# A change to a kernel

A Trainium2 kernel in raw Bass. Each change is traced through the code before it is run; then its result is given, and at the end why.

## The inputs

From the reference program:

~~~python
D_MODEL = 1024
BATCH = 1
SEQ = 512
DEPTH = 1
DEC_BATCH = 8
DEC_SEQ = 4
PAST_LEN = 2048
PAGE_SIZE = 128
HEAD_DIM = 64
POOL_WINDOWS = (2, 4, 8, 16)
POOL_GROUP = D_MODEL // 16
POOL_WIDTH = POOL_GROUP * len(POOL_WINDOWS)
POOL_BUF = max(POOL_WINDOWS) - 1
NSA_HEADS = D_MODEL // 128
NSA_KV_HEADS = 2
NSA_HPG = NSA_HEADS // NSA_KV_HEADS
NSA_WIDTH = NSA_HEADS * HEAD_DIM
KV_WIDTH = 2 * NSA_KV_HEADS * HEAD_DIM
CMP_BLOCK = 32
CMP_STRIDE = 16
SLC_BLOCK = 64
SLC_TOPK = 16
WINDOW = 512
SEL_Q_BLOCK = 32
WIN_Q_BLOCK = 128
MEM_TOKENS = 256
MEM_HEADS = 4
MEM_WIDTH = MEM_HEADS * HEAD_DIM
NUM_BUCKETS = 32
MAX_DISTANCE = 128
N_EXPERTS = 32
TOP_K = 4
D_FF = D_MODEL
SWIGLU_ALPHA = 1.702
SWIGLU_LIMIT = 7.0
MOE_BLOCK = 64
N_BRANCH = 3
EPS = 1e-6
IN_SPLITS = (POOL_WIDTH, NSA_WIDTH, MEM_WIDTH, KV_WIDTH, KV_WIDTH, KV_WIDTH, 3 * NSA_HEADS, N_BRANCH * D_MODEL)
D_IN = sum(IN_SPLITS)
SCALE = HEAD_DIM ** -0.5
kernel_name = "hybrid_pool_nsa_memxattn_moe_step"
~~~

The reference program's inputs, by name, type and shape:

~~~text
x_prompt: float32 [1, 512, 1024]
x_sample: float32 [8, 4, 1024]
cache_cmp_kv: float32 [1, 160, 128, 2, 2, 64]
cache_slc_kv: float32 [1, 160, 128, 2, 2, 64]
cache_win_kv: float32 [1, 8, 512, 2, 2, 64]
cache_mem_kv: float32 [1, 8, 256, 2, 4, 64]
state_pool: float32 [1, 8, 15, 256]
page_table: int32 [8, 16]
mem_prompt: float32 [1, 256, 1024]
rel_bias: float32 [32, 8]
norm1_g: float32 [1, 1024]
w_in: float32 [1, 1024, 4888]
nsa_qk_norm: float32 [1, 4, 64]
mem_qk_norm: float32 [1, 2, 64]
cmp_w: float32 [1, 2, 32, 64, 64]
cmp_pe: float32 [1, 2, 32, 64]
pool_w: float32 [1, 4, 64, 64]
pool_scale: float32 [1, 256]
mem_norm_g: float32 [1, 1024]
w_mem_kv: float32 [1, 1024, 512]
w_up_pool: float32 [1, 256, 1024]
w_up_nsa: float32 [1, 512, 1024]
w_up_mem: float32 [1, 256, 1024]
w_out: float32 [1, 1024, 1024]
norm2_g: float32 [1, 1024]
router_w: float32 [1, 1024, 32]
router_b: float32 [1, 32]
w_gu: float32 [1, 32, 1024, 2048]
b_gu: float32 [1, 32, 2048]
w_down: float32 [1, 32, 1024, 1024]
b_down: float32 [1, 32, 1024]
~~~

## The kernel

This version passes the check below. Parts that the changes do not touch are left out, as marked.

~~~python
import math
from contextlib import ExitStack
import numpy as np
import concourse.bass as bass
from concourse import mybir
F32 = mybir.dt.float32
BF16 = mybir.dt.bfloat16
I32 = mybir.dt.int32
U32 = mybir.dt.uint32
ALU = mybir.AluOpType
ACT = mybir.ActivationFunctionType
AX = mybir.AxisListType.X
D = 1024
NP_TOK = 512
NS = 8
TS = 4
NTOK = NP_TOK + NS * TS
# ... lines 18 to 23 left out
MEM = 256
# ... lines 25 to 31 left out
NCMP_P = NP_TOK // SUB - 1
SHIFTS = NCMP_P + 8 * (NP_TOK // 128 - 1)
# ... lines 34 to 41 left out
HALF = NTOK // 2
# ... lines 43 to 45 left out
OVER = -(-NTOK // SLOTS) - 1
NBLK = (NTOK * TOPK - NE) // SLOTS + NE
# ... lines 48 to 55 left out
def shape_constants():
# ... lines 57 to 61 left out
    def onehot(dist, rows):
        out = np.zeros((rows,) + dist.shape, np.float32)
# ... lines 64 to 66 left out
        if rows > 32:
# ... lines 68 to 110 left out
    inv = np.zeros((128, 2, NP_TOK), np.float32)
    for ch in range(256):
        w = (2, 4, 8, 16)[ch // 64]
        inv[ch % 128, ch // 128] = 1.0 / np.minimum(np.arange(NP_TOK) + 1, w)
# ... lines 115 to 126 left out
def lay_out(a):
# ... lines 128 to 131 left out
    for n, rows in enumerate([f["x_all"][128 * t:128 * t + ROWS[t]] for t in range(NT)] + [f["mem"][0:128], f["mem"][128:256]]):
        turned[n, :, 0:KD * len(rows)] = rows.reshape(len(rows), KD, 128).transpose(2, 1, 0).reshape(128, -1)
# ... lines 134 to 178 left out
    f["cache_mem"] = np.concatenate([mk[:, :, :, 0].transpose(0, 4, 3, 2, 1).reshape(NS, 128, 512),
# ... lines 180 to 191 left out
def build_program(nc, i, o, stop_after=99):
    ctx = ExitStack()
    with ctx:
        of_phase = []
        def sem(name):
            of_phase.append(nc.alloc_semaphore(name=name))
            return of_phase[-1]
        def lasting(name):
            return nc.alloc_semaphore(name=name)
# ... lines 201 to 204 left out
        def scratch(name, shape, dt=F32):
            return nc.dram_tensor(name, shape, dt, kind="Internal").ap()
        arena = ctx.enter_context(nc.sbuf_tensor("arena", [128, 53000], F32))
        psum = ctx.enter_context(nc.psum_tensor("psum", [128, 8, 512], F32))
        cursor = [0]
        def take(*dims, dt=F32):
            n = int(np.prod(dims))
            words = n if dt in (F32, I32, U32) else -(-n // 2)
            at = arena[:, cursor[0]:cursor[0] + words]
# ... lines 214 to 222 left out
        def bank(b, n=1):
            return psum[:, b] if n == 1 else psum[:, b:b + n]
# ... lines 225 to 236 left out
        bias_cmp_p = arena[:, 53000 - 8 * SHIFTS:53000].rearrange("p (h m) -> p h m", h=8)
        w_gb_at = 53000 - 8 * SHIFTS - 6 * KD * 128
        hT = take(KD, NTOK)
        gates = take(NT, 24)
        oT_at = cursor[0]
        oT_nsa = take(4, NTOK)
        oT_mem = take(2, NTOK)
        oT_pool = take(2, NTOK)
        tail_base = cursor[0]
        qT = take(4, NTOK)
        qmT = take(2, NTOK)
        ksT = take(NTOK)
        kwT = take(NTOK)
        kmT = take(2, MEM)
# ... lines 251 to 256 left out
        mT = take(KD, MEM)
# ... lines 258 to 263 left out
        zt = arena[:, oT_at:oT_at + 2 * WTOK].rearrange("p (b n) -> p b n", b=2)
# ... lines 265 to 275 left out
        table = [arena[:, a:a + BIASL] for a in at_words]
        scr_desc = scratch("scr_desc", [8, 128 * BIASL])
# ... lines 278 to 280 left out
        u_prompt = take(2, 16 + NP_TOK)
        u_sample = take(2, NS, 16 + TS)
        sum_a = take(2, 16 + NP_TOK)
        sum_b = take(2, 16 + NP_TOK)
        ssum_a = take(2, NS, 16 + TS)
        ssum_b = take(2, NS, 16 + TS)
        dT = take(2, NTOK)
        inv_count = take(2, NP_TOK)
# ... lines 289 to 301 left out
        scr_gate = scratch("scr_gate", [FILL, 128, NTOK])
        page_row = arena[:, 52424:52552].bitcast(U32)
        page_list = arena[:, 52424:52552].bitcast(I32)
        pe_bias = arena[:, 52552:52554]
        assert early_end <= w_u_at
        s_cw = lasting("s_cw")
        s_pg = sem("s_pg")
        s_ix = sem("s_ix")
        s_sub = [lasting(f"s_sub{n}") for n in range(3)]
        s_subw = [lasting(f"s_subw{n}") for n in range(3)]
# ... lines 312 to 318 left out
        f_w = lasting("f_w")
# ... lines 320 to 349 left out
        s_uo = lasting("s_uo")
# ... lines 351 to 358 left out
        s_tw = lasting("s_tw")
# ... lines 360 to 394 left out
        sub_buf = lambda s: sub_rows[:, s % 3] if s % 3 < 2 else arena[:, third_at:third_at + ROWF]
        page_of = lambda buf, pg: buf[:, PAGE_W * pg:PAGE_W * pg + PAGE_W]
        SP_PAGES, ACT_PAGES, POOL_PAGES = range(0, 7), range(7, 10), range(10, PAGES)
        def load_page(eng, dst, table, s, pg, sem):
            at = PAGES * s + pg
            first = eng.value_load(page_row[0:1, at:at + 1], min_val=0, max_val=n_rows - 128)
            eng.dma_start(dst, i[table][bass.ds(first, 128)]).then_inc(sem, 16)
        def gather_page(pool, dst, table, s, pg, sem):
            at = PAGES * s + pg
            pool.indirect_dma_start(dst, None, i[table], bass.IndirectOffsetOnAxis(page_row[:, at:at + 1], 0)).then_inc(sem, 16)
# ... lines 405 to 410 left out
        with nc.Block() as block:
            @block.sync
            def _(sp):
# ... lines 414 to 432 left out
                for dst, name in ((ident, "c_ident"), (cols[:, 0:5], "c_cols"), (iota32, "c_iota32")):
                    sp.dma_start(dst, i[name]).then_inc(s_const, 16)
# ... lines 435 to 506 left out
            def _(act):
# ... lines 508 to 570 left out
                def pooled(k, h):
# ... lines 572 to 576 left out
                    act.activation(u_prompt[:, k, 16 + HALF:], b[:, 0:NP_TOK - HALF], ACT.Copy).then_inc(s_ue, 1)
                    act.activation(u_sample[:, k, :, 16:], b[:, NP_TOK - HALF:HALF].rearrange("p (s t) -> p s t", t=TS),
                                   ACT.Copy).then_inc(s_ue, 1)
                    act.activation(u_new[:, k], b[:, NP_TOK - HALF:HALF], ACT.Copy).then_inc(s_ue, 1)
# ... lines 581 to 618 left out
            def _(dve):
# ... lines 620 to 691 left out
                W = 16 + NP_TOK
                WS = 16 + TS
                for k in range(2):
# ... lines 695 to 703 left out
                    dve.tensor_tensor(dT[:, k, 0:NP_TOK], a[:, 16:W], u[:, 16:W], ALU.subtract).then_inc(s_dT, 1)
                dve.wait_ge(s_he, 2)
                for k in range(2):
# ... lines 707 to 718 left out
                    dve.tensor_tensor(dT[:, k, NP_TOK:].rearrange("p (s t) -> p s t", t=TS), z_[:, :, 16:WS],
# ... lines 720 to 748 left out
            def _(pe):
# ... lines 750 to 855 left out
                for k in range(2):
                    mm = pe.transpose(bank(2)[0:15, k * 128:k * 128 + 128], u_prompt[:, k, 16 + NP_TOK - 15:], ident)
# ... lines 858 to 882 left out
        sc_m = take(MEM)
# ... lines 884 to 897 left out
        qm_rows = take(2, NS, 32)
# ... lines 899 to 912 left out
        assert cursor[0] <= 53000 - 8 * SHIFTS
        cache_at = lambda r, s: cache[:, (s + 2) % 4] if r == 0 else win_flat if s == 0 else cache[:, s - 1]
        mem_rows = x.rearrange("p n d -> p (n d)")[:, 0:4096].rearrange("p (s c) -> p s c", s=4)
        win_flat = hT.rearrange("p k t -> p (k t)")[:, 0:4096]
        win_rows = win_flat.rearrange("p (s c) -> p s c", s=4)
        spare = x.rearrange("p n d -> p (n d)")[:, 4096:5120]
        o_rows = spare[:, 0:256].rearrange("p (r c) -> p r c", r=2)
        pT_m = spare[:, 256:512].rearrange("p (a n) -> p a n", a=2)
        p_exp = spare[:, 256:512].rearrange("p (r n) -> p r n", r=2)
# ... lines 922 to 934 stand in the diff
            sp.dma_start(dst, i["win_kt"][4 * r + s]).then_inc(s_wl[s], 16)
        SPILL_AT = 4
        OF_SP, OF_ACT, OF_POOL = range(3)
        def owner(r, s, pg):
            if (r, s) in ((1, 2), (1, 3)):
                return (OF_SP, OF_ACT, OF_POOL, OF_POOL if pg // 4 % 2 else OF_SP)[pg % 4]
            if (r, s) in ((0, 2), (1, 1)):
                return (OF_SP, OF_SP, OF_SP, OF_POOL)[pg % 4]
            return (OF_SP, OF_SP, OF_POOL, OF_POOL)[pg % 4]
# ... lines 944 to 947 left out
        def load_selected(eng, r, s, q, who=0):
            for pg in range(4 * q, 4 * q + 4):
                if owner(r, s, pg) == who:
                    load_page(eng, selected_page(r, s, pg), "cache_slc", 4 * r + s, pg, s_cl[r][q])
# ... lines 952 to 958 left out
        gate_scratch = scratch("gate_scratch", [NS * NH * TS, 3])
        s_sc = lasting("s_sc")
        s_gs = sem("s_gs")
        s_gl = lasting("s_gl")
# ... lines 963 to 977 left out
        s_rr, s_qr, s_b3 = sem("s_rr"), sem("s_qr"), lasting("s_b3")
        f_p, f_e, f_s = sem("f_p"), sem("f_e"), sem("f_s")
        fill_out = arena[:, early_end:early_end + FILL * NTOK].rearrange("p (j t) -> p j t", j=FILL)
        kvT = sub_rows[:, 0].rearrange("p (c j g n) -> p c j g n", c=2, j=8, g=2)
        new_rows = arena[:, third_at:third_at + ROWF]
        subs = lambda s: NSUB if s < NS else NP_TOK // SUB
        with nc.Block() as block:
            @block.sync
            def _(sp):
                load_sub(sp, 2, SP_PAGES)
                sp.wait_ge(s_gs, 16 * NS)
                sp.dma_start(gate_rows, gate_scratch.rearrange("(r p) n -> p r n", r=2)).then_inc(s_gl, 16)
                for s in range(3, NS):
                    sp.wait_ge(s_cw_mm, 2 * (s - 2))
# ... lines 992 to 997 stand in the diff
                        for a in range(2):
                            at = 128 * c + 64 * g
                            sp.dma_start(new_rows[0:32].rearrange("p (c j g a d) -> p c j g a d", c=2, j=8, g=2, a=2)[:, c, :, g, a],
                                         out_cp[:, at:at + 64].rearrange("(n j a) d -> n j a d", j=8, a=2)[:, :, a]
                                         ).then_inc(s_subp, 16)
                sp.wait_ge(s_tw, 16 * NH)
                sp.wait_ge(f_s, 16 * FILL)
                sp.wait_ge(s_uo, 32)
                for q in range(4):
                    for s in range(2):
                        load_selected(sp, 0, s, q)
                sp.wait_ge(s_cw_mm, 2 * NS)
                for q in range(4):
                    load_selected(sp, 0, 3, q)
# ... lines 1012 to 1031 left out
            def _(act):
# ... lines 1033 to 1061 left out
                for s in range(NS):
# ... lines 1063 to 1070 left out
                    if s == 0:
# ... lines 1072 to 1074 left out
                        for dst, name in ((oh_cmp, "c_oh_cmp"), (oh_new, "c_oh_new"), (covers[0:NCMP_S], "c_covers"),
                                          (force, "c_force")):
                            act.dma_start(dst, i[name]).then_inc(s_sc, 16)
                        act.dma_start(mask_new, i["c_mask_new"].rearrange("p (r c) -> p r c", r=2)).then_inc(s_sc, 16)
                    if s == 1:
                        act.wait_ge(s_tw, 16 * NH)
                        for dst, name in ((oh_slc, "c_oh_slc"), (oh_win, "c_oh_win"), (bias_win, "c_mask_win")):
                            act.dma_start(dst, i[name]).then_inc(s_sc, 16)
# ... lines 1083 to 1085 left out
                    if 2 <= s < 6:
                        load_memory(act, 0, s - 2)
                    if s == FILL:
                        act.wait_ge(s_spill, 16)
                        for n in range(4):
                            load_window(act, 0, n)
                for q in (0, 2):
                    copy_group(act, cp, 0, q)
                after(NS - 1)
# ... lines 1095 to 1100 stand in the diff
                keys_in(NS)
            @block.vector
            def _(dve):
                link = linked(dve, s_d2, [0])
                dve.tensor_tensor(both_halves, ident[:, 0:64], ident[:, 64:128], ALU.add).then_inc(s_bh, 1)
                dve.wait_ge(s_cw, 48)
                cp = dve.tensor_copy
                def after(s):
                    n = subs(s) - 1
# ... lines 1110 to 1124 left out
                def tables():
                    dve.wait_ge(s_sc, 16 * 12)
                    link(dve.memset(rel_rows, 0.0))
                    for t in range(TS):
                        q = slice(32 * t, 32 * t + 32)
                        dst = rel_rows[q].rearrange("b (s h t) -> b t s h", s=4, t=TS)[:, t]
                        dve.tensor_copy(dst, rel4[q].unsqueeze(1).to_broadcast([32, 4, 8])).then_inc(s_rr, 1)
                    link(dve.memset(q_rows, 0.0))
                    link(dve.memset(qm_rows, 0.0))
                    for g in range(2):
                        q = slice(64 * g, 64 * g + 64)
                        for p in range(4):
                            dst = q_rows[q].rearrange("d s (p g t) -> d g p s t", p=4, g=2)[:, g, p]
                            dve.tensor_copy(dst, qT[q, p, NP_TOK:].rearrange("d (s t) -> d s t", t=TS)).then_inc(s_qr, 1)
                    for mp in range(2):
                        for m2 in range(2):
                            q = slice(64 * m2, 64 * m2 + 64)
                            m = 2 * mp + m2
                            dve.tensor_copy(qm_rows[q, mp, :, 4 * m:4 * m + 4],
                                            qmT[q, mp, NP_TOK:].rearrange("d (s t) -> d s t", t=4)).then_inc(s_qr, 1)
# ... lines 1145 to 1157 left out
            def _(pe):
                def tokens(c):
# ... lines 1160 to 1164 left out
                    rows = new_rows[0:n].rearrange("p (c j g f) -> p c j g f", c=2, j=8, g=2)
                    for q in range(4):
                        if c:
                            pe.wait_ge(s_kv[q], 1)
                        for jj in range(2):
                            for g in range(2):
                                at = 2 * jj + g
                                mm = pe.transpose(bank(q)[:, at * n:(at + 1) * n], rows[:, c, 2 * q + jj, g], ident[0:n, 0:n])
# ... lines 1173 to 1246 left out
        phase_over()
        s_d3 = sem("s_d3")
        d_mx = sem("d_mx")
        d_ex = sem("d_ex")
        d_pn = sem("d_pn")
        d_px = sem("d_px")
        d_nw = sem("d_nw")
        d_pk = sem("d_pk")
        d_sb = sem("d_sb")
# ... lines 1256 to 1262 stand in the diff
        S_ = lambda n: [(n % 2, ("S", n))]
        P_ = lambda r: [(4 + q, ("p", r, q)) for q in range(4)] + [(1, ("pn", r))]
        WP_ = lambda r: [(4, ("w", r)), (5, ("wn", r))]
# ... lines 1266 to 1274 stand in the diff
        bank_of = lambda *name: next(b for b, n_ in use_no if n_ == name)
        def to_fill(pe, b, *name):
            if use_no[b, name]:
                pe.wait_ge(free[b], use_no[b, name])
        def filled(eng, b, *name):
            eng.wait_ge(full[b], use_no[b, name] + 1)
        def emptied(eng, b, *name):
            eng.wait_ge(free[b], use_no[b, name] + 1)
        quarter_of = lambda ap, n: ap.rearrange("p (a v t) -> p v a t", a=n, v=2)[:, 0]
        spare_late = lambda q: oT_nsa[:, 2 * q - 4:2 * q - 2, 0:512].rearrange("p s (b v t) -> p v s b t", b=2, v=2)[:, 0]
        sc_w, pT_w = oT_mem[:, 0, 0:512], oT_mem[:, 1, 0:512]
        with nc.Block() as block:
            @block.sync
            def _(sp):
                for q in range(4):
                    load_selected(sp, 0, 2, q)
                for q in range(4):
# ... lines 1292 to 1310 stand in the diff
                    for s in range(2, 4):
                        gather_selected(pool, 0, s, q)
                for q in range(4):
                    gather_selected(pool, 1, 1, q)
                filled(pool, 3, "wv", 0)
                for q in range(4):
                    gather_selected(pool, 1, 0, q)
                filled(pool, 2, "sv", 0)
                for q in range(4):
# ... lines 1320 to 1322 left out
            def _(act):
                copy = lambda a, b: act.activation(a, b, ACT.Copy)
                for b in (2, 3, 0, 1):
                    filled(act, b, "bias", b)
# ... lines 1327 to 1334 left out
                def memory(r):
                    act.wait_ge(d_mx, max_no(M, r))
                    n = BATCH.index((r, M, 0))
                    exponentials(M, r, sc_m, bank(n % 2)[:, 0:MEM], 3, 4, 1.0).then_inc(free[n % 2], 1)
                def selected(r):
                    act.wait_ge(d_mx, max_no(S, r))
                    exponentials(S, r, scores, scores, 11, 12).then_inc(d_ex, 1)
                    for q in (0, 2):
                        filled(act, 4 + q, "p", r, q)
                        copy(probT[:, 4 * q:4 * q + 4].rearrange("p a n -> p (a n)"), bank(4 + q)).then_inc(free[4 + q], 1)
                def window(r):
                    act.wait_ge(d_mx, max_no(W_, r))
                    exponentials(W_, r, sc_w, sc_w, 16, 17)
                    exponentials(W_, r, new_sc[:, r, 1], new_sc[:, r, 1], 16, 18).then_inc(d_ex, 1)
                def memory_turned(r):
                    filled(act, 6, "m", r)
                    copy(pT_m, bank(6)[:, 0:256].rearrange("p (a n) -> p a n", a=2)).then_inc(free[6], 1)
                def window_turned(r):
                    filled(act, 4, "w", r)
                    copy(pT_w, bank(4)).then_inc(free[4], 1)
                def heads_out(r):
                    filled(act, 6, "o", r)
                    for g in range(2):
                        q = slice(64 * g, 64 * g + 64)
                        rows = bank(6)[q, 0:128].rearrange("d (s p g t) -> d g p s t", s=4, p=4, g=2)[:, g]
                        ins = act.activation(oT_nsa[q, :, NP_TOK + 16 * r:NP_TOK + 16 * r + 16].rearrange("d p (s t) -> d p s t", s=4),
                                             rows, ACT.Copy)
                    ins.then_inc(free[6], 1)
                def memory_out(r):
                    b = bank_of("om", r)
                    filled(act, b, "om", r)
                    for mp in range(2):
                        for m2 in range(2):
                            q = slice(64 * m2, 64 * m2 + 64)
                            rows = bank(b)[q, 128 * mp:128 * mp + 128].rearrange("d (s m t) -> d m s t", s=4, t=4)
                            ins = act.activation(oT_mem[q, mp, NP_TOK + 16 * r:NP_TOK + 16 * r + 16].rearrange("d (s t) -> d s t", s=4),
                                                 rows[:, 2 * mp + m2], ACT.Copy)
                    ins.then_inc(free[b], 1)
                compressed(0)
                compressed(1)
                memory(0)
                window(0)
# ... lines 1377 to 1395 stand in the diff
            @block.vector
            def _(dve):
                link = linked(dve, s_d3, [0])
                filled(dve, 5, "bias", 5)
                dve.tensor_copy(bias_cmp[:, 0:NCMP_S], bank(5)[:, 0:NCMP_S]).then_inc(free[5], 1)
                filled(dve, 6, "bias", 6)
                dve.tensor_tensor(bias_new, mask_new, bank(6)[:, 0:32].unsqueeze(1).to_broadcast([128, 2, 32]),
                                  ALU.add).then_inc(free[6], 1)
                filled(dve, 4, "bias", 4)
# ... lines 1405 to 1410 left out
                def small(r):
                    b = 2 + r
                    filled(dve, b, "small", r)
# ... lines 1414 to 1420 left out
                def importance(r):
                    filled(dve, 4 + r, "c", r)
# ... lines 1423 to 1429 left out
                def choose(r):
                    filled(dve, 7, "im", r)
# ... lines 1432 to 1446 left out
                def first_rows(r):
                    filled(dve, 2 + r, "cv", r)
                    dve.tensor_scalar(o_rows[:, r], bank(2 + r)[:, 0:128], gate_rows[:, r, 0:1], None, ALU.mult).then_inc(free[2 + r], 1)
                def memory_max(r):
                    n = BATCH.index((r, M, 0))
                    filled(dve, n % 2, "S", n)
                    dve.tensor_reduce(stats[:, r, 3:4], bank(n % 2)[:, 0:MEM], AX, ALU.max, negate=True).then_inc(d_mx, 1)
                def memory_rows(r):
                    b = bank_of("mv", r)
                    filled(dve, b, "mv", r)
                    link(dve.reciprocal(stats[:, r, 5:6], stats[:, r, 4:5]))
                    dve.tensor_scalar(om_rows[:, r], bank(b)[:, 0:256], stats[:, r, 5:6], None, ALU.mult).then_inc(free[b], 1)
                def quarter(n):
                    r, _, q = BATCH[n]
                    filled(dve, n % 2, "S", n)
                    sl = scores[:, 512 * q:512 * q + 512]
                    if q == 0:
                        dve.wait_ge(d_sb, r + 1)
                    biased(sl, bank(n % 2), sl, r, 6 + q).then_inc(free[n % 2], 1)
                def selected_max(r):
                    n = BATCH.index((r, S, 3))
                    dve.tensor_copy(scores[:, PAST:], new_sc[:, r, 0]).then_inc(d_nw, 1)
                    emptied(dve, n % 2, "S", n)
                    dve.wait_ge(d_nw, r + 1)
                    dve.tensor_reduce(stats[:, r, 11:12], stats[:, r, 6:11], AX, ALU.min).then_inc(d_mx, 1)
                def window_max(r):
                    n = BATCH.index((r, W_, 0))
                    filled(dve, n % 2, "S", n)
                    biased(sc_w, bank(n % 2), bias_win, r, 14).then_inc(free[n % 2], 1)
                    emptied(dve, n % 2, "S", n)
                    dve.tensor_reduce(stats[:, r, 16:17], stats[:, r, 14:16], AX, ALU.min).then_inc(d_mx, 1)
                def selected_turned(r):
                    for q in (1, 3):
                        filled(dve, 4 + q, "p", r, q)
                        dve.tensor_copy(probT[:, 4 * q:4 * q + 4].rearrange("p a n -> p (a n)"), bank(4 + q)).then_inc(free[4 + q], 1)
                    filled(dve, 1, "pn", r)
                    dve.tensor_copy(probT[0:32, 16], bank(1)[0:32, 0:128]).then_inc(free[1], 1)
                def window_turned(r):
                    filled(dve, 5, "wn", r)
                    dve.tensor_copy(pT_wn[0:32], bank(5)[0:32, 0:128]).then_inc(free[5], 1)
                def selected_rows(r):
                    dve.wait_ge(d_ex, exp_no(S, r))
                    link(dve.reciprocal(stats[:, r, 13:14], stats[:, r, 12:13]))
                    link(dve.tensor_tensor(stats[:, r, 13:14], gate_rows[:, r, 1:2], stats[:, r, 13:14], ALU.mult))
                    filled(dve, 2 + r, "sv", r)
                    emptied(dve, 3 - r, "wv", r)
                    dve.scalar_tensor_tensor(o_rows[:, r], bank(2 + r)[:, 0:128], stats[:, r, 13:14], o_rows[:, r], ALU.mult,
                                             ALU.add).then_inc(free[2 + r], 1)
                def window_rows(r):
                    dve.wait_ge(d_ex, exp_no(W_, r))
# ... lines 1497 to 1499 left out
                    filled(dve, 3 - r, "wv", r)
# ... lines 1501 to 1507 left out
                memory_max(0)
                importance(0)
                importance(1)
                window_max(0)
# ... lines 1512 to 1514 left out
                quarter(2)
                quarter(3)
                window_turned(0)
                quarter(4)
                quarter(5)
                selected_max(0)
                first_rows(1)
                memory_rows(0)
# ... lines 1523 to 1539 stand in the diff
            @block.tensor
# ... lines 1541 to 1546 stand in the diff
                pe.matmul(bank(6)[:, 0:32], rel_rows, oh_new, start=True, stop=True).then_inc(full[6], 1)
                pe.matmul(bank(4), rel_rows, oh_win, start=True, stop=True).then_inc(full[4], 1)
                def small(r):
                    b = 2 + r
                    to_fill(pe, b, "small", r)
                    for s, rows in enumerate(rows_of_seq):
                        pe.matmul(bank(b)[rows, 0:NCMP_S], q_rows[:, 4 * r + s], kcT[:, 4 * r + s, 0:NCMP_S],
                                  start=True, stop=True, tile_position=(0, 32 * s))
                    q4 = q_rows[:, 4 * r:4 * r + 4].rearrange("p s q -> p (s q)")
                    pe.matmul(bank(b)[:, 128:160], q4, ksT[:, NP_TOK:], start=True, stop=True)
                    pe.matmul(bank(b)[:, 160:192], q4, kwT[:, NP_TOK:], start=True, stop=True).then_inc(full[b], 1)
                def score(n):
                    r, kind, q = BATCH[n]
                    b = n % 2
                    for s in range(4):
                        if kind == S:
                            if s == 0:
                                pe.wait_ge(s_cl[r][q], selected_there(r, q, False))
                                pe.wait_ge(s_cs[r][q], selected_there(r, q, True))
                        elif kind == W_:
                            pe.wait_ge(s_wl[s], 16 * (r + 1))
                        else:
                            pe.wait_ge(s_ml[s], 16 * (r + 1))
                    to_fill(pe, b, "S", n)
# ... lines 1571 to 1577 stand in the diff
                            out = bank(b)[rows]
                            if kind == W_:
                                keys = window_of(r)[:, s, 0:512]
                            elif (r, s) == (1, 1) and q >= 2:
                                keys, out = spare_late(q), out.rearrange("p (s b t) -> p s b t", s=2, b=2)
                            else:
                                pages_of = spare_pages if (r, s) == (1, 1) else cache_at(r, s)
                                keys = quarter_of(pages_of[:, 4 * PAGE_W * q:4 * PAGE_W * q + 4 * PAGE_W], 4)
                                out = out.rearrange("p (a t) -> p a t", a=4)
                            mm = pe.matmul(out, q_rows[:, 4 * r + s], keys, start=True, stop=True, tile_position=(0, 32 * s))
                    mm.then_inc(full[b], 1)
# ... lines 1589 to 1592 left out
                def compressed_rows(r):
                    emptied(pe, 4 + r, "c", r)
                    to_fill(pe, 2 + r, "cv", r)
                    for s, rows in enumerate(rows_of_seq):
                        mm = pe.matmul(bank(2 + r)[rows, 0:128], pT_c[0:NCMP_S, r, rows], v_cmp[0:NCMP_S, 4 * r + s],
# ... lines 1598 to 1602 left out
                def turn_memory(r):
                    n = BATCH.index((r, M, 0))
                    emptied(pe, n % 2, "S", n)
                    to_fill(pe, 6, "m", r)
                    for a in range(2):
                        mm = pe.transpose(bank(6)[:, 128 * a:128 * a + 128], sc_m[:, 128 * a:128 * a + 128], ident)
                    mm.then_inc(full[6], 1)
                def memory_rows(r):
                    b = bank_of("mv", r)
                    emptied(pe, 6, "m", r)
# ... lines 1613 to 1619 stand in the diff
                    pe.wait_ge(d_ex, exp_no(S, r))
                    for q in range(4):
                        to_fill(pe, 4 + q, "p", r, q)
                        for a in range(4):
                            at = 128 * (4 * q + a)
                            mm = pe.transpose(bank(4 + q)[:, 128 * a:128 * a + 128], scores[:, at:at + 128], ident)
                        mm.then_inc(full[4 + q], 1)
                    to_fill(pe, 1, "pn", r)
                    pe.transpose(bank(1)[0:32, 0:128], scores[:, PAST:], ident).then_inc(full[1], 1)
                def selected_rows(r):
                    to_fill(pe, 2 + r, "sv", r)
                    for a in range(SUB + 1):
# ... lines 1632 to 1636 left out
                        for s, rows in enumerate(rows_of_seq):
                            lhs, v = (probT[:, a, rows], selected_page(r, s, a)[:, 128:256]) if a < SUB else \
                                     (probT[0:32, 16, rows], v_slc[0:32, 4])
                            mm = pe.matmul(bank(2 + r)[rows, 0:128], lhs, v, start=(a == 0), stop=(a == SUB),
                                           tile_position=(0, 32 * s))
                    mm.then_inc(full[2 + r], 1)
                def turn_window(r):
                    pe.wait_ge(d_ex, exp_no(W_, r))
                    to_fill(pe, 4, "w", r)
                    for a in range(4):
                        mm = pe.transpose(bank(4)[:, 128 * a:128 * a + 128], sc_w[:, 128 * a:128 * a + 128], ident)
                    mm.then_inc(full[4], 1)
                    to_fill(pe, 5, "wn", r)
                    pe.transpose(bank(5)[0:32, 0:128], new_sc[:, r, 1], ident).then_inc(full[5], 1)
                def window_rows(r):
                    emptied(pe, 4, "w", r)
                    emptied(pe, 5, "wn", r)
                    to_fill(pe, 3 - r, "wv", r)
                    for a in range(5):
                        for s, rows in enumerate(rows_of_seq):
                            lhs, v = (pT_w[:, 128 * a:128 * a + 128][:, rows], window_of(r)[:, s, 512 + 128 * a:640 + 128 * a]) if a < 4 else \
                                     (pT_wn[0:32, rows], v_win[0:32, 4])
                            mm = pe.matmul(bank(3 - r)[rows, 0:128], lhs, v, start=(a == 0), stop=(a == 4),
                                           tile_position=(0, 32 * s))
                    mm.then_inc(full[3 - r], 1)
                def turn_rows(r):
                    emptied(pe, 2 + r, "sv", r)
                    to_fill(pe, 6, "o", r)
                    pe.transpose(bank(6)[:, 0:128], o_rows[:, r], ident).then_inc(full[6], 1)
                def turn_memory_rows(r):
                    b = bank_of("om", r)
                    emptied(pe, bank_of("mv", r), "mv", r)
                    to_fill(pe, b, "om", r)
                    for mp in range(2):
                        mm = pe.transpose(bank(b)[:, 128 * mp:128 * mp + 128], om_rows[:, r, 128 * mp:128 * mp + 128], ident)
# ... lines 1672 to 1676 left out
                score(0)
                score(1)
                compressed_rows(0)
                compressed_rows(1)
                score(2)
                score(3)
                turn_memory(0)
                turn_window(0)
                score(4)
                score(5)
# ... lines 1687 to 1706 stand in the diff
        phase_over()
        cursor[0] = phase_base
        RING = 4
        bias_q = take(8, NP_TOK)
        probs = take(RING, 8, 512)
        probT_p = take(2, 2, 512)
        peak = take(2, 8)
        total = take(2, 8)
        scale_of = take(2, 8)
# ... lines 1716 to 1718 left out
        s_x_again = lasting("s_x_again")
        s_hT_again = lasting("s_hT_again")
        g_w = [lasting(f"g_w{n}") for n in range(6)]
        TILES = NP_TOK // 128
        SLC, WIN, CMP, MEMB = range(4)
        GROUPS_P = [(kind, t) for t in reversed(range(TILES)) for kind in (MEMB, CMP, SLC, WIN)]
# ... lines 1725 to 1758 left out
        with nc.Block() as block:
            @block.sync
            def _(sp):
                for p in range(4):
                    for h in (2 * p, 2 * p + 1):
                        sp.dma_start(bias_q[:, h], scr_desc[h][127:127 + 128 * (BIASL - 1)]
                                     .rearrange("(p m) -> p m", p=128)[:, 0:NP_TOK]).then_inc(s_tl[p], 16)
# ... lines 1766 to 1772 left out
            def _(pool):
                for i_q, (n, p) in enumerate(q_steps):
# ... lines 1775 to 1777 left out
                    if kind == MEMB:
                        pool.tensor_tensor(mem_probs(n), mem_probs(n), c[:, 0:4].unsqueeze(2).to_broadcast([128, 4, MEM]),
# ... lines 1780 to 1783 left out
                    else:
                        w = 128 * (t + 1)
                        for g in range(2):
                            rows = probs[:, n % RING, 4 * g + p, 0:w]
                            ins = pool.tensor_scalar(rows, rows, c[:, g:g + 1], None, ALU.mult)
                        ins.then_inc(a_pr, 1)
            @block.scalar
            def _(act):
                copy = lambda a, b, **k: act.activation(a, b, ACT.Copy, **k)
                def turned(j):
                    n, a = v_steps[j]
                    rows = NCMP_P if GROUPS_P[n][0] == CMP else 128
# ... lines 1796 to 1798 left out
                    copy(probT_p[0:rows, j % 2, 0], bank(4)[0:rows]).then_inc(a_ta, 1)
# ... lines 1800 to 1808 left out
                def exponentials(i_q):
# ... lines 1810 to 1821 left out
                    else:
                        w = 128 * (t + 1)
                        for g in range(2):
                            rows = probs[:, n % RING, 4 * g + p, 0:w]
                            act.wait_ge(a_sc, 2 * i_q + g + 1)
                            act.activation(rows, rows, ACT.Exp, bias=top[:, g:g + 1], scale=-1.0,
# ... lines 1828 to 1836 left out
            def _(dve):
                link = linked(dve, s_d4, [0])
                def turned(j):
                    n, a = v_steps[j]
                    rows = NCMP_P if GROUPS_P[n][0] == CMP else 128
# ... lines 1842 to 1844 left out
                    dve.tensor_copy(probT_p[0:rows, j % 2, 1], bank(5)[0:rows]).then_inc(a_td, 1)
# ... lines 1846 to 1899 left out
                        dve.tensor_tensor(c[:, 0:2], tot[:, 0:2], gate[:, 1 + kind, :, p], ALU.mult).then_inc(a_rc, 1)
                for slot in range(SLOTS_P):
                    if (j := turn_at(slot)) is not None:
                        turned(j)
                    if slot < len(q_steps):
                        scores_of(slot, 0)
                    if 0 <= slot - 1 < len(q_steps):
                        scales(slot - 1)
                    if slot < len(q_steps):
# ... lines 1909 to 1914 stand in the diff
                    b = 2 * (i_q % 2)
                    tok = slice(128 * t, 128 * t + 128)
                    if i_q >= 2:
                        if GROUPS_P[q_steps[i_q - 2][0]][0] == MEMB:
                            pe.wait_ge(a_ex, 2 * i_q - 2)
                        else:
                            pe.wait_ge(a_sc, 2 * i_q - 2)
                    halves = [slice(64 * g, 64 * g + 64) for g in range(2)]
                    if kind == MEMB:
                        for mp in range(2):
                            for m2, q in enumerate(halves):
                                mm = pe.matmul(bank(b + m2)[:, 256 * mp:256 * mp + 256], qmT[q, mp, tok], kmT[q, mp],
                                               start=True, stop=True)
                                if mp:
# ... lines 1929 to 1941 left out
                def turn(j):
# ... lines 1943 to 1945 left out
                    for g in range(2):
                        if j:
                            pe.wait_ge((a_ta, a_td)[g], j)
                        for k in range(4):
# ... lines 1950 to 1955 left out
                            rows = NCMP_P if kind == CMP else 128
                            mm = pe.transpose(bank(4 + g)[0:rows, 128 * k:128 * k + 128], src, ident)
                        mm.then_inc(a_tp, 1)
                def values(j):
# ... lines 1960 to 1965 left out
                    if kind == MEMB:
                        for mp in range(2):
                            for a in range(2):
                                for m2 in range(2):
                                    at = 256 + 64 * (2 * mp + m2)
                                    mm = pe.matmul(out_bank(n)[64 * m2:64 * m2 + 64, 128 * mp:128 * mp + 128],
                                                   zm[:, a, at:at + 64], probT_p[:, j % 2, m2, 128 * (2 * mp + a):128 * (2 * mp + a) + 128],
# ... lines 1973 to 2002 left out
        cursor[0] = tail_base
        w_up = take(KD, D)
        w_out = take(KD, D)
        mixT = take(KD, NTOK)
        sig = take(2, NTOK)
        prod = take(2, NTOK)
        top = cursor[0]
        cursor[0] = tail_base
# ... lines 2011 to 2015 left out
        assert cursor[0] <= tail_base + KD * D
# ... lines 2017 to 2019 left out
        before = take(128)
# ... lines 2021 to 2038 left out
        hot_blk = arena[:, w_gb_at:w_gb_at + NT * TOPK * 2 * (NBLK + 1)].rearrange("p (k v b) -> p k v b", v=2, b=NBLK + 1)
# ... lines 2040 to 2054 left out
        z_z, z_w = sem("z_z"), lasting("z_w")
        scr_h = scratch("scr_h", [NTOK, D])
        y_of = scratch("y_of", [4096 + NTOK, D])
        hT_at = oT_at - 120 - KD * NTOK
        ring_at = [hT_at, tail_base + KD * D, tail_base]
        free_at = tail_base + 2 * KD * D
        wide_at = w_gb_at + 4096 - 2 * 4096 - 1024
        end_at = [wide_at, wide_at + 4096, hT_at, hT_at + 4096, free_at]
        last_at = tail_base + KD * D
        ring = [arena[:, at:at + RING_W] for at in ring_at]
        e_in = [lasting(f"e_in{n}") for n in range(WRING)]
        cursor_after = cursor[0]
        cursor[0] = tail_base + 2 * KD * D + KD * NTOK
# ... lines 2068 to 2082 left out
        p_bd = lasting("p_bd")
        p_be = lasting("p_be")
# ... lines 2085 to 2105 left out
        made = lambda u: arena[:, w_gb_at + KD * 128 * (u % 6):w_gb_at + KD * 128 * (u % 6) + NTOK]
# ... lines 2107 to 2119 left out
        with nc.Block() as block:
            @block.sync
            def _(sp):
                sp.dma_start(w_up, i["w_up"].rearrange("(k p) n -> p k n", p=128)).then_inc(g_wu, 16)
                for u in range(6, 24):
# ... lines 2125 to 2130 left out
                    if u == 6:
                        sp.dma_start(w_out, i["w_out"].rearrange("(k p) n -> p k n", p=128)).then_inc(g_wo, 16)
                        for dst, src in ((router_w, i["router_w"].rearrange("(k p) n -> p k n", p=128)),
# ... lines 2134 to 2137 left out
                            sp.dma_start(dst, src).then_inc(g_rc, 16)
# ... lines 2139 to 2205 left out
            def _(dve):
                link = linked(dve, s_d5, [0])
                dve.memset(zeros, 0.0).then_inc(z_z, 1)
                for u in range(24):
# ... lines 2210 to 2213 left out
                    dst = mixT[:, c] if b == 0 else prod[:, s]
                    if b and u >= 2:
                        dve.wait_ge(g_mx, u - 1)
                    dve.tensor_tensor(two(dst), psum[:, 4 * s + 2:4 * s + 4, 0:HALF], two(sig[:, s]), ALU.mult).then_inc(g_pr, 1)
# ... lines 2218 to 2484 left out
        cursor[0] = tail_base + 2 * KD * D + KD * NTOK + GROUPS_E * 256
# ... lines 2486 to 2530 left out
        four = lambda n: arena[:, end_at[n]:end_at[n] + D * CHUNKS[n]].rearrange("p (c n) -> p c n", n=D)
        x_end = lambda n: x[:, n]
        last_rows = lambda n: arena[:, last_at + D * n:last_at + D * n + D]
# ... lines 2534 to 2548 left out
        with nc.Block() as block:
# ... lines 2550 to 2587 left out
            def _(pool):
                def gather(b):
                    pool.tensor_copy(row_from[:, 0:G].unsqueeze(1), slot_from[:, bass.ds(b, 1)]).then_inc(e_ix, 1)
                    pool.wait_ge(e_ix, b)
                    for g in range(G):
                        pool.sem_inc(e_sent, 1)
                        pool.indirect_dma_start(xg[:, g], None, h_quarters, bass.IndirectOffsetOnAxis(row_from[:, g:g + 1], 0),
                                                bounds_check=4 * NTOK - 1, oob_is_err=False).then_inc(e_g, 16)
                for g in range(G):
                    pool.indirect_dma_start(xg[:, g], None, h_quarters, bass.IndirectOffsetOnAxis(slot_from[:, 0, g:g + 1], 0),
                                            bounds_check=4 * NTOK - 1, oob_is_err=False).then_inc(e_g, 16)
# ... lines 2599 to 2602 left out
                with pool.Fori(0, NBLK // 9) as nine:
                    with pool.If(9 * nine < blocks):
                        with pool.Fori(0, 9) as one:
                            b = 9 * nine + one
                            with pool.If(b < blocks):
# ... lines 2608 to 2612 left out
                                for g in range(G):
                                    pool.wait_ge(e_yc, G * b + G + g + 1)
                                    pool.sem_inc(e_sent, 1)
                                    pool.indirect_dma_start(y_quarters, bass.IndirectOffsetOnAxis(row_to[:, g:g + 1], 0),
                                                            y_rows[:, g], None, bounds_check=LAST_PLANE + 4 * NTOK - 1, oob_is_err=False
# ... lines 2618 to 2820 left out
~~~

## The check

Each version is built for the chip and then run in the instruction-level simulator with its race detector on. The run must end, and the outputs must be finite and agree with the reference within bounds. A version can fail by a data race, a semaphore race, a deadlock, NaN or inf, wrong values, a read of memory that it has not written, or a refusal by the build. The simulator fills memory that was never written with NaN and refuses most reads of bytes that still belong to an earlier tile.

## Change 1, to the kernel above

~~~diff
--- before.py
+++ after.py
@@ -922,13 +922,16 @@
         om_rows = spare[:, 512:1024].rearrange("p (r c) -> p r c", r=2)
         pT_c = spare[:, 768:1024].rearrange("p (r n) -> p r n", r=2)
         def load_memory(sp, r, s):
-            sp.dma_start(mem_rows[:, s], i["cache_mem"][4 * r + s]
-                         ).then_inc(s_ml[s], 16)
+            dst = stripes[:, 2 * s:2 * s + 2] if r else mem_rows[:, s].rearrange("p (v c) -> p v c", v=2)
+            sp.dma_start(dst, i["cache_mem"][4 * r + s].rearrange("p (v c) -> p v c", v=2)).then_inc(s_ml[s], 16)
         s_ml = [lasting(f"s_ml{n}") for n in range(4)]
         s_wl = [lasting(f"s_wl{n}") for n in range(4)]
         s_cs = [[lasting(f"s_cs{r}_{q}") for q in range(4)] for r in range(2)]
         s_cl = [[lasting(f"s_cl{r}_{q}") for q in range(4)] for r in range(2)]
         s_spill = sem("s_spill")
+        s_q_spill, s_q_again = sem("s_q_spill"), lasting("s_q_again")
+        stripes = arena[:, tail_base:tail_base + 8 * NTOK].rearrange("p (k c) -> p k c", k=8)[:, :, 0:NP_TOK]
+        scr_q = scratch("scr_q", [128, 8, NP_TOK])
         scr_hT = scratch("scr_hT", [128, KD * NTOK])
         def load_window(sp, r, s):
             dst = win_rows[:, s] if r == 0 else mem_rows[:, s]
@@ -992,6 +995,7 @@
                     load_sub(sp, s, SP_PAGES)
                     if s == SPILL_AT:
                         sp.dma_start(scr_hT, hT.rearrange("p k t -> p (k t)")).then_inc(s_spill, 16)
+                        sp.dma_start(scr_q, stripes).then_inc(s_q_spill, 16)
                 sp.wait_ge(s_cw_mm, 2 * 6)
                 for c in range(2):
                     for g in range(2):
@@ -1095,6 +1099,9 @@
                 for q in (0, 2):
                     copy_group(act, cp, 1, q)
                 keys_in(NS - 1)
+                act.wait_ge(s_q_spill, 16)
+                for n in range(4):
+                    load_memory(act, 1, n)
                 for c in range(2):
                     blocks_in(NS, c)
                 after(NS)
@@ -1256,7 +1263,7 @@
         full = [sem(f"full{b}") for b in range(8)]
         free = [sem(f"free{b}") for b in range(8)]
         C, M, S, W_ = range(4)
-        BATCH = [(0, M, 0), (0, W_, 0)] + [(0, S, q) for q in range(4)] + [(1, M, 0), (1, S, 0), (1, W_, 0)] + [(1, S, q) for q in (1, 2, 3)]
+        BATCH = [(0, M, 0), (0, W_, 0)] + [(0, S, q) for q in range(4)] + [(1, M, 0), (1, W_, 0)] + [(1, S, q) for q in range(4)]
         SOFT = [(C, 0), (C, 1), (M, 0), (W_, 0), (S, 0), (M, 1), (W_, 1), (S, 1)]
         max_no = lambda kind, r: SOFT.index((kind, r)) + 1
         exp_no = lambda kind, r: [k for k in SOFT if k[0] != M].index((kind, r)) + 1
@@ -1266,9 +1273,9 @@
         IN_BANKS = ([(b, ("bias", b)) for b in range(7)] + [(2, ("small", 0)), (3, ("small", 1))]
                     + [(4, ("c", 0)), (5, ("c", 1))] + S_(0) + S_(1)
                     + [(2, ("cv", 0)), (7, ("im", 0)), (3, ("cv", 1)), (7, ("im", 1))] + S_(2) + S_(3) + [(6, ("m", 0))] + WP_(0)
-                    + S_(4) + S_(5) + [(2, ("mv", 0)), (3, ("wv", 0))] + P_(0) + [(2, ("sv", 0))]
-                    + S_(6) + [(6, ("m", 1)), (3, ("mv", 1)), (6, ("o", 0)), (7, ("om", 0)), (5, ("om", 1))]
-                    + S_(7) + S_(8) + S_(9) + WP_(1) + S_(10) + [(2, ("wv", 1))] + S_(11) + P_(1) + [(3, ("sv", 1)), (6, ("o", 1))])
+                    + S_(4) + S_(5) + [(2, ("mv", 0)), (3, ("wv", 0))] + P_(0) + S_(6) + [(2, ("sv", 0))]
+                    + S_(7) + [(6, ("m", 1)), (3, ("mv", 1)), (6, ("o", 0)), (7, ("om", 0)), (5, ("om", 1))]
+                    + WP_(1) + S_(8) + [(2, ("wv", 1))] + S_(9) + S_(10) + S_(11) + P_(1) + [(3, ("sv", 1)), (6, ("o", 1))])
         use_no = {}
         for b, name in IN_BANKS:
             use_no[b, name] = sum(1 for b_, n_ in use_no if b_ == b)
@@ -1292,19 +1299,16 @@
                     load_selected(sp, 1, 1, q)
                 filled(sp, 2, "mv", 0)
                 for s in range(4):
-                    load_memory(sp, 1, s)
+                    load_window(sp, 1, s)
                 filled(sp, 3, "wv", 0)
                 for q in range(4):
                     load_selected(sp, 1, 0, q)
                 filled(sp, 2, "sv", 0)
-                for s in range(2, 4):
-                    load_selected(sp, 1, s, 0)
-                filled(sp, 3, "mv", 1)
-                for s in range(4):
-                    load_window(sp, 1, s)
-                for q in range(1, 4):
+                for q in range(4):
                     for s in range(2, 4):
                         load_selected(sp, 1, s, q)
+                filled(sp, 3, "mv", 1)
+                sp.dma_start(stripes, scr_q).then_inc(s_q_again, 16)
             @block.gpsimd
             def _(pool):
                 for q in range(4):
@@ -1377,19 +1381,16 @@
                 memory_turned(0)
                 window_turned(0)
                 selected(0)
+                memory(1)
                 filled(act, 2, "sv", 0)
-                for q in range(2):
+                for q in range(4):
                     for s in range(2, 4):
                         load_selected(act, 1, s, q, OF_ACT)
-                memory(1)
                 memory_turned(1)
+                window(1)
                 heads_out(0)
-                for q in range(2, 4):
-                    for s in range(2, 4):
-                        load_selected(act, 1, s, q, OF_ACT)
                 memory_out(0)
                 memory_out(1)
-                window(1)
                 window_turned(1)
                 selected(1)
                 heads_out(1)
@@ -1523,17 +1524,16 @@
                 choose(1)
                 window_rows(0)
                 selected_turned(0)
+                memory_max(1)
                 selected_rows(0)
                 mask_blocks(1)
-                memory_max(1)
+                window_max(1)
                 memory_rows(1)
-                quarter(7)
-                window_max(1)
-                quarter(9)
                 window_turned(1)
-                quarter(10)
+                quarter(8)
                 window_rows(1)
-                quarter(11)
+                for n in range(9, 12):
+                    quarter(n)
                 selected_max(1)
                 selected_turned(1)
                 selected_rows(1)
@@ -1541,6 +1541,7 @@
             def _(pe):
                 rows_of_seq = [slice(32 * s, 32 * s + 32) for s in range(4)]
                 window_of = lambda r: mem_rows if r else win_rows
+                memory_of = lambda r, s, v: stripes[:, 2 * s + v] if r else mem_rows[:, s, 512 * v:512 * v + 512]
                 for q in range(4):
                     pe.sem_inc(full[q], 1)
                 pe.matmul(bank(5)[:, 0:NCMP_S], rel_rows, oh_cmp, start=True, stop=True).then_inc(full[5], 1)
@@ -1571,7 +1572,7 @@
                     if kind == M:
                         for mp in range(2):
                             for s, rows in enumerate(rows_of_seq):
-                                mm = pe.matmul(bank(b)[rows, 0:MEM], qm_rows[:, mp, 4 * r + s], mem_rows[:, s, 256 * mp:256 * mp + 256],
+                                mm = pe.matmul(bank(b)[rows, 0:MEM], qm_rows[:, mp, 4 * r + s], memory_of(r, s, 0)[:, 256 * mp:256 * mp + 256],
                                                start=(mp == 0), stop=(mp == 1), tile_position=(0, 32 * s))
                     else:
                         for s, rows in enumerate(rows_of_seq):
@@ -1613,7 +1614,7 @@
                     to_fill(pe, b, "mv", r)
                     for a in range(2):
                         for s, rows in enumerate(rows_of_seq):
-                            mm = pe.matmul(bank(b)[rows, 0:256], pT_m[:, a, rows], mem_rows[:, s, 512 + 256 * a:768 + 256 * a],
+                            mm = pe.matmul(bank(b)[rows, 0:256], pT_m[:, a, rows], memory_of(r, s, 1)[:, 256 * a:256 * a + 256],
                                            start=(a == 0), stop=(a == 1), tile_position=(0, 32 * s))
                     mm.then_inc(full[b], 1)
                 def turn_selected(r):
@@ -1687,20 +1688,19 @@
                 memory_rows(0)
                 window_rows(0)
                 turn_selected(0)
+                score(6)
                 selected_rows(0)
-                score(6)
                 turn_memory(1)
+                score(7)
                 memory_rows(1)
                 turn_rows(0)
                 turn_memory_rows(0)
                 turn_memory_rows(1)
-                score(7)
+                turn_window(1)
                 score(8)
-                score(9)
-                turn_window(1)
-                score(10)
                 window_rows(1)
-                score(11)
+                for n in range(9, 12):
+                    score(n)
                 turn_selected(1)
                 selected_rows(1)
                 turn_rows(1)
@@ -1909,6 +1909,7 @@
                         scores_of(slot, 1)
             @block.tensor
             def _(pe):
+                pe.wait_ge(s_q_again, 16)
                 def queries(i_q):
                     n, p = q_steps[i_q]
                     kind, t = GROUPS_P[n]
~~~

### Trace

1. The hunks in order.
- 922: `load_memory` sends r=1 to `stripes`, r=0 to `mem_rows`, both with increments of 16 on `s_ml[s]`. New `s_q_spill`, `s_q_again`, `stripes`, `scr_q`.
- 992: SP copies `stripes` to `scr_q` at s=4.
- 1095: ACT waits for `s_q_spill` and issues four r=1 memory loads in the second block.
- 1256 and 1266: `BATCH` puts (1, W_, 0) at 7 and the r=1 quarters at 8 to 11; `IN_BANKS` follows.
- SP loads window 1 after `mv` 0, all its r=1 pages for s=2,3 after `sv` 0, and restores `stripes` after `mv` 1.
- 1377 and 1523: ACT and DVE are reordered.
- 1541, 1571, 1613: `memory_of` selects the operands.
- 1687: PE is reordered.
- 1909: PE waits for `s_q_again` first in the prompt block.

2. What is `stripes`? From `tail_base` the takes are `qT` 4*544, `qmT` 2*544, `ksT` 544 and `kwT` 544, together 8*544 words. `stripes` is therefore columns 0:512 of those eight rows, their prompt parts. The sample columns 512:544 stay. `tables()` reads `qT[q, p, NP_TOK:]` and `qmT[q, mp, NP_TOK:]`; `small` reads `ksT[:, NP_TOK:]` and `kwT[:, NP_TOK:]`. Are the sample operands overwritten? No: the slice `[:, :, 0:NP_TOK]` excludes them.

3. Shapes. `cache_mem[4r+s]` has 1024 columns, split into v=2 by c=512. `stripes[:, 2s:2s+2]` is [128, 2, 512]. `memory_of(r, s, 0)[:, 256*mp:...]` covers keys and `memory_of(r, s, 1)[:, 256*a:...]` covers values; for r=0 the latter is `mem_rows[:, s, 512+256a:768+256a]`, as before. Every matmul operand takes partitions from dim 0. These are legal.

4. Can the load overwrite `stripes` before the spill has read it? `act.wait_ge(s_q_spill, 16)` precedes the four loads, and 16 is the full count of the only DMA on that semaphore. It closes. The restore waits on `filled(sp, 3, "mv", 1)`; PE issues `score(6)`, which reads the keys, before `memory_rows(1)`, which reads the values, and matmuls complete in program order. The restore is itself ordered before prompt reads by PE's `s_q_again` wait. Left-out prompt readers on other engines cannot be inspected.

5. Now the counts of `s_ml[n]`. In the second block ACT runs `if 2 <= s < 6: load_memory(act, 0, s - 2)`, so s=2 issues the first DMA on `s_ml[0]` and s=5 the first on `s_ml[3]`. Later in the same block ACT runs `load_memory(act, 1, n)` for n=0..3, giving a second DMA with 16 on each. The only wait added between them is on `s_q_spill`, which says nothing about the r=0 load.

6. Who waits on `s_ml`? The printed one is PE's in the next block: `pe.wait_ge(s_ml[s], 16 * (r + 1))`. `score(0)` is (0, M, 0) and waits for 16; `score(6)` is (1, M, 0) and waits for 32. The old r=1 loads were issued by SP after `filled(sp, 2, "mv", 0)`, hence after PE had passed the wait for 16. That order is gone.

7. Can different increments meet the 16? Both DMAs for n are issued before `score(0)` begins. The Trainium skill's DMA page says two DMAs in flight on one semaphore can let the first DMA's wait pass on increments of the second, and that completion is not FIFO per issuing engine. With 10 increments of the first load and 6 of the second, the wait at 16 is met while part of `mem_rows[:, n]` is stale.

8. Does another line order the first load before the second? On ACT between them stand `load_window`, `copy_group`, `after` and `keys_in`, with no printed wait on `s_ml`. The bodies of `after` and `keys_in`, and some loop lines, are left out. Does the block end settle it? `s_ml` is `lasting`, unlike the `sem` ones listed in `of_phase`, and the next block still waits on it, so nothing printed shows that DMAs are drained there. Even a drain would not stop the second load's increments from mixing with the first's inside the block, though PE would then read landed data. The suspicion stands.

9. Does `s_wl` have the same trouble? The r=0 windows are loaded in the second block; the r=1 ones are issued by SP after `mv` 0. PE's `score(1)` passed its wait for 16 on all `s_wl[s]` before `memory_rows(0)`. So the second increment is ordered behind the first wait. The destination `mem_rows` was last read by `memory_rows(0)` too, and `mv` 0 marks that done.

10. Bank order. PE's bank 0 uses go S4, S6, S8, S10; bank 1 goes S5, pn 0, S7, S9, S11, pn 1; bank 5 goes p(0,1), om 1, wn 1, p(1,1); bank 2 goes mv 0, sv 0, wv 1; bank 3 goes wv 0, mv 1, sv 1; bank 6 goes m 1, o 0, p(1,2), o 1. `IN_BANKS` lists the same orders, so `use_no` agrees.

11. Deadlock. DVE does `memory_max(1)` after `selected_turned(0)`, matching PE's `score(6)` after `turn_selected(0)`. ACT's `memory(1)` then frees bank 0 and PE can run `turn_memory(1)`. `window_max(1)` needs `score(7)`; ACT's `window(1)` needs that maximum; PE reaches `turn_window(1)` after `memory_rows(1)`, whose `m` 1 copy ACT does first. `om` 1 needs DVE's `memory_rows(1)`, which is next after `window_max(1)`; ACT's `memory_out(1)` then frees bank 5 for `wn` 1. PE's `score(8)` waits for pages that SP, ACT and Pool issue after `sv` 0, already past. No cycle appears.

12. Counters `d_mx` and `d_ex` against `SOFT`: the maxima come S0, M1, W1, S1 and the exponentials S0, W1, S1, as `SOFT` lists them. `sc_w` is rewritten by `window_max(1)` only after `score(7)` is full, behind PE's `turn_window(0)` reads. `quarter(8)` is the new q=0 and follows `mask_blocks(1)`. `pT_m` is rewritten after `m` 1, behind `memory_rows(0)`. All hold.

13. Weighing. The reorder, banks and spill hold. The fault is the pair of unordered DMAs on `s_ml[n]` with a wait for 16 on the total. It depends on the program order, not on timing, so a race detector can name it on every run; in a real timing the first loads would probably have landed. The expected first failure is a semaphore race at the `s_ml` wait of `score(0)`; the remaining doubt is an unseen wait in the left-out ACT lines.

Verdict before the run: it fails with a semaphore race (chance of passing: 27 in 100).

### Result

The version failed with a semaphore race.

~~~text
SemaphoreRace: PE (I-4717) waits for semaphore $110 s_ml3 >= 16, which can be met by Activation (I-2928) (incremented it to 16) and also by Activation (I-2990) (incremented it to 32): on hardware the wait may pass after either.
~~~

## Trying a fix

Steps 5 to 8 found this. PE's I-4717 is `score(0)`'s wait for `s_ml3 >= 16`; Activation's I-2928 is the r=0 load, I-2990 the added r=1 load. The second load must follow the first's full count, for all four semaphores.

~~~diff
--- before.py
+++ after.py
@@ -1102,4 +1102,5 @@
                 act.wait_ge(s_q_spill, 16)
                 for n in range(4):
+                    act.wait_ge(s_ml[n], 16)
                     load_memory(act, 1, n)
                 for c in range(2):
~~~

Each r=1 load is now issued only after the r=0 load on its semaphore has given all 16 increments, so the second increment is ordered after those that PE's wait for 16 counts. The new wait needs only DMAs that ACT itself issued earlier, so it adds no deadlock, and PE's wait for 32 is unchanged. The doubt is a race on `stripes` with a left-out reader, which the first fault may have hidden. Chance of passing: 85 in 100.

The patched version passed the check.

The pass confirms that the added waits cure the fault in the simulator (the patched version was not run on a chip). On each semaphore the r=1 load can no longer overlap the r=0 load, and ACT's later work is held until the first loads land. "The second load must follow the first's full count" is too strong: a semaphore of its own for each round, set in `load_memory` and in PE's wait in `score`, would remove the shared count too.

## Why change 1 failed

By the rule on the Trainium skill's DMA page, partial increments of two DMAs in flight on one semaphore can add up to a count that neither has reached, so the page asks for one semaphore per in-flight slot. Before the change SP issued the r=1 loads behind `filled(sp, 2, "mv", 0)`, after PE's r=0 wait. A chip can be harmed, since PE may read `mem_rows` too early, unless the end of the block drains the DMAs, which nothing printed shows; neither version was run on a chip.

The trace in hindsight. Steps 5 to 8 decided it, and they hold. Step 8 rested on the left-out bodies of `after` and `keys_in` and on left-out loop lines; the failing result shows that nothing there orders the named pair. The pass of the patched version, which keeps the new score sequence, settles for the simulator that the banks, the spill, the restore and the reordering of steps 4 and 9 to 12 hold. It also settles the prompt readers of `stripes` that step 4 could not see.

To carry over. When a DMA is moved to an earlier place, check that its semaphore's previous increment, or the wait that counts it, is ordered before the DMA is issued. If not, and a wait asks for less than the total of the loads in flight, wait for that increment's full count first, or give the DMA a semaphore of its own, as the DMA page asks for each in-flight slot.
